# A change to a kernel

A Trainium2 kernel in raw Bass. Each change is traced through the code before it is run; then its result is given, and at the end why.

## The inputs

From the reference program:

~~~python
D_MODEL = 1024
BATCH = 1
SEQ = 256
DEPTH = 1
D_MIX = D_MODEL
D_A = D_MIX // 2
D_B = D_MIX - D_A
A_GROUPS = 8
A_GROUP_DIM = D_A // A_GROUPS
CHUNK = 128
B_HEADS = 8
HEAD_DIM = D_B // B_HEADS
DILATED_BRANCHES = ((128, 1), (512, 4), (2048, 16))
ROPE_THETA = 10000.0
D_IN = 2 * D_A + 3 * D_B
N_KEYS = 128
N_EXPERTS = N_KEYS * N_KEYS
PEER_HEADS = 8
PEER_TOPK = 16
D_KEY = 256
PEER_TOKEN_BLOCK = 128
EPS = 1e-6
DEPTH_2 = 2
CHUNK_2 = 64
QBLOCK = 128
HEAD_DIM_2 = 64
HEADS_A = 8
HEADS_B = 8
WIDTH_A = HEADS_A * HEAD_DIM_2
WIDTH_B = HEADS_B * HEAD_DIM_2
D_MIX_2 = WIDTH_A + WIDTH_B
IDX_HEADS = 8
IDX_DIM = 64
TOPK_MAX = 256
N_BUCKETS = 32
MAX_DISTANCE = 128
ALPHA = (2.0 * DEPTH_2) ** 0.25
DN_BETA = (8.0 * DEPTH_2) ** -0.25
LN_EPS = 1e-5
SPLIT_SIZES = (WIDTH_A, WIDTH_A, WIDTH_A, WIDTH_A,
               WIDTH_B, WIDTH_B, WIDTH_B, WIDTH_B,
               IDX_HEADS * IDX_DIM, IDX_DIM, IDX_HEADS)
N_IN = int(sum(SPLIT_SIZES))
def setup_inputs(seed=0):
    out = dict(first_inputs(seed))
    for name, value in second_inputs(seed + 1).items():
        if name != "x":
            out[name + "_2"] = value
    return out
def setup_inputs(seed=0):
    import zlib
    import numpy as np
    out = dict(_drawn_inputs(seed))
    spreads = {}
    factors = {'ln_v_g': 3.63,
     'ln_v_b': 3.498,
     'b_spatial': 3.227,
     'out_norm_a_g': 3.397,
     'out_norm_b_g': 3.49,
     'norm2_g': 3.085,
     'final_norm_g': 2.819,
     'rel_bias_2': 6.848}
    for name, (base, spread) in spreads.items():
        noise = np.random.default_rng([zlib.crc32(name.encode()), seed]).standard_normal(out[name].shape)
        drawn = base * np.exp(spread * noise) if base else spread * noise
        out[name] = __import__('jax').numpy.asarray(drawn.astype(out[name].dtype))
    for name, factor in factors.items():
        out[name] = (out[name] * factor).astype(out[name].dtype)
    return out
~~~

## The kernel

This version passes the check below. Parts that the changes do not touch are left out, as marked.

~~~python
import math
from contextlib import ExitStack
import numpy as np
import concourse.bass as bass
from concourse import mybir
F32 = mybir.dt.float32
F32R = mybir.dt.float32r
F16 = mybir.dt.float16
U32 = mybir.dt.uint32
ALU = mybir.AluOpType
ACT = mybir.ActivationFunctionType
AX = mybir.AxisListType
P = 128
T = 256
NB = T // P
D = 1024
KC = D // P
HD = 64
NH = 8
NK = 128
TOPK = 16
LAYERS = 2
EPS = 1e-6
LN_EPS = 1e-5
SCALE = HD ** -0.5
ALPHA = (2.0 * LAYERS) ** 0.25
BIG = 1e30
# ... lines 28 to 36 stand in the diff
GATE_PARTS = 2
GATE_SCALE = 2.0 ** 14
# ... lines 39 to 45 left out
def constants():
# ... lines 47 to 52 left out
    rows = lambda a: a.reshape(NB, P, -1).transpose(1, 0, 2).reshape(P, -1)
# ... lines 54 to 75 left out
    where, at = {}, 0
# ... lines 77 to 79 left out
    return where, np.concatenate([np.asarray(a, np.float32) for a in parts.values()], 1)
EARLY = 2 * NB * HD + NB * T + SPAN
U_IN = 0
U_OUT = U_IN + 20
U_QUERY = U_OUT + 8
U_PEER1 = U_QUERY + 16
U_AMID = U_PEER1 + U_AHEAD
U_DOWN = U_PEER1 + NK
U_LAYER = U_DOWN + NK
# ... lines 89 to 95 stand in the diff
def first_plan():
    before = {3: [("relative", 0)], 10: [("turned", 0)], 11: [("scores", 0)], 13: [("scores", 1), ("exps", 0)],
# ... lines 98 to 110 left out
LAYER_GROUPS = ["qI", "kI", "qA", "kA", "qB", "kB", "vB", "vA", "gA", "gB"]
def layer_plan():
    before = {6: [("turn_w", 0)], 7: [("index", 0), ("top", 0)], 9: [("index", 1)], 10: [("bias", 0)],
              14: [("stick_z", 0)], 15: [("stick_z", 1)], 16: [("top", 1), ("stick_exp", 0)], 17: [("stick_exp", 1)],
              18: [("stick_ln", 0)], 19: [("stick_ln", 1)],
              20: [("stick_sp", 0), ("stick_sp", 1)], 21: [("tail", 0)], 22: [("tail", 1)],
              23: [("tail_exp", 0), ("scores", 0)], 24: [("tail_exp", 1)], 25: [("exps", 0)],
              27: [("probs", 0), ("bias", 1)], 28: [("values", 0)], 29: [("scores", 1)],
# ... lines 119 to 121 left out
        for part in range(1 if name == "kI" else 4):
# ... lines 123 to 126 left out
def amid_after(quad):
    if quad == QUADS - 1:
        return AMID - 1
# ... lines 130 to 136 stand in the diff
    if g < G_QUERY:
        return U_OUT + 4 * (g - G_OUT + 1)
    if g < G_LAYER:
        return U_QUERY + 4 * (g - G_QUERY + 1)
    layer, j = divmod(g - G_LAYER, G_PER_LAYER)
# ... lines 142 to 148 stand in the diff
        sb = lambda name, shape, dt=F32: ctx.enter_context(nc.sbuf_tensor(name, shape, dt))
        psum = lambda name, shape: ctx.enter_context(nc.psum_tensor(name, shape, F32))
        sem = lambda name: ctx.enter_context(nc.semaphore(name))
        def home(first):
# ... lines 153 to 160 stand in the diff
        def const(name):
            first, n = where[name]
            return cst_early[:, first:first + n] if first < EARLY else cst[:, first - EARLY:first - EARLY + n]
        ident, iota, suffix, ones = const("ident"), const("iota"), const("suffix"), const("ones")
# ... lines 165 to 168 left out
        X = sb("X", [P, NB, D])
        home(192)
        XTh = sb("XTh", [P, KC, T], F32R)
        XTl = sb("XTl", [P, KC, T], F32R)
        gain = sb("gain", [P, 4, KC])
        RB = sb("RB", [P, T])
        GF = sb("GF", [KC, P])
# ... lines 176 to 178 left out
        ring = sb("ring", [P, SLOTS, UNIT])
        ringh = sb("ringh", [P, SLOTS, UNIT], F32R)
        ringl = sb("ringl", [P, SLOTS, UNIT], F32R)
# ... lines 182 to 184 left out
        lsum = sb("lsum", [P, NB, NH])
        rsum = sb("rsum", [P, NB, NH])
# ... lines 187 to 194 stand in the diff
        m8 = sb("m8", [P, 8])
        GP = sb("GP", [P, GATE_PARTS, T], F16)
        ln_eps = sb("ln_eps", [P, 1])
        at = [0]
        def place(n):
            v = flat[:, at[0]:at[0] + n]
            at[0] += n
            assert at[0] <= NK * T
            return v
        XN = place(2048).rearrange("p (b d) -> p b d", b=NB)
# ... lines 205 to 221 left out
        SM1 = place(2048).rearrange("p (h s) -> p h s", h=NH)
        assert at[0] <= 24576
# ... lines 224 to 230 stand in the diff
        CAND = WK.rearrange("p b n k -> p (b n k)").rearrange("p (b h k) -> p b h k", b=NB, h=NH)
        V16 = place(512).rearrange("p (b n k) -> p b n k", b=NB, n=2 * NH)
        IX = place(512).bitcast(U32).rearrange("p (b n k) -> p b n k", b=NB, n=2 * NH)
        IXF = place(512).rearrange("p (b n k) -> p b n k", b=NB, n=2 * NH)
        SC = place(256).rearrange("p (b h k) -> p b h k", b=NB, h=NH)
        CI = place(256).bitcast(U32).rearrange("p (b h k) -> p b h k", b=NB, h=NH)
# ... lines 237 to 242 stand in the diff
        KW, KD = place(256), PICKT[:, 2, :]
        TM = [place(1024).rearrange("p (b d) -> p b d", b=NB) for _ in range(4)]
        VAT, GAT, VBT, GBT = TM
# ... lines 246 to 255 left out
        XTF = XN.rearrange("p b d -> p (b d)").rearrange("p (c t) -> p c t", c=KC)
        W4 = psum("W4", [P, 4, 512])
        A4 = psum("A4", [P, 4, 512])
        IOTA, TG = A4[:, 0, 0:P], A4[:, 2:4, 0:T]
        CF = W4[:, 3, :].rearrange("p (a b h k) -> p a b h k", a=2, b=NB, h=NH)
        EQ = A4[:, :, :].rearrange("p b n -> p (b n)").rearrange("p (h k j) -> p h k j", h=NH, k=TOPK)
# ... lines 262 to 267 stand in the diff
        unit_used = sem("unit_used")
        rest_in = sem("rest_in")
# ... lines 270 to 273 left out
        dve_step, act_step = sem("dve_step"), sem("act_step")
        sq_done, sqrt_done, rows_ready = sem("sq_done"), sem("sqrt_done"), sem("rows_ready")
        tr_done, tr_act, tr_dve = sem("tr_done"), sem("tr_act"), sem("tr_dve")
# ... lines 277 to 281 left out
        gmax_ready, gexp_done, pick_ready, pickT_done, pickT_ready = (sem(n) for n in (
            "gmax_ready", "gexp_done", "pick_ready", "pickT_done", "pickT_ready"))
        u_gelu = sem("u_gelu")
# ... lines 285 to 292 stand in the diff
        rel_done, rel_out = sem("rel_done"), sem("rel_out")
        z_done, z_ready, z_ln, sp_ready, tail_done, tail_sub, stick_exp, stick_done = (sem(n) for n in (
# ... lines 295 to 301 left out
        hi_done, lo_done, tr_lo = sem("hi_done"), sem("lo_done"), sem("tr_lo")
# ... lines 303 to 306 left out
        hh_done, hl_done = sem("hh_done"), sem("hl_done")
# ... lines 308 to 310 left out
        def _(sp):
# ... lines 312 to 363 left out
        def _(pool):
# ... lines 365 to 369 left out
            def split_low(u):
                slot = u % SLOTS
                pool.wait_ge(hi_done, u + 1)
                pool.tensor_tensor(ringl[:, slot, :], ring[:, slot, :], ringh[:, slot, :].bitcast(F32), ALU.subtract)\
                    .then_inc(lo_done, 1)
            for u in range(U_PEER1):
                split_low(u)
                if u == 0:
                    pool.dma_start(cst_early, consts[:, 0:EARLY]).then_inc(small_in[0], 16)
                if u == SLOTS - 1:
                    pool.dma_start(LV, rows[:, 0:1024]).then_inc(small_in[2], 16)
                    pool.dma_start(bias_s[:], bsT).then_inc(small_in[3], 16)
                if u == 2 * SLOTS:
                    pool.dma_start(WST.rearrange("p g q -> p (g q)"), wsT).then_inc(wst_in, 16)
                    pool.dma_start(keysT.rearrange("p a k -> p (a k)"), skT).then_inc(wst_in, 16)
# ... lines 385 to 390 stand in the diff
                if u == 4 * SLOTS:
# ... lines 392 to 405 stand in the diff
            pool.wait_ge(lo_done, U_LAYER + SLOTS - 1)
            split_low(U_LAYER + SLOTS - 1)
            pool.wait_ge(skew_out, 16)
            pool.dma_start(BT, bass.AP(skewed.tensor, T - P - 1, [[TABLE, P], [SPAN, NH], [1, 3 * P]])).then_inc(bias_in, 16)
# ... lines 410 to 418 left out
        def _(pe):
# ... lines 420 to 424 left out
            def product(dst, stationary, moving, start, stop):
                passes = ((0, 0), (0, 1), (1, 0))
                for n, (a, b) in enumerate(passes):
                    last = pe.matmul(dst, stationary[a], moving[b], start=start and n == 0, stop=stop and n == 2,
                                     skip_group_check=True)
                return last
# ... lines 431 to 621 left out
                return last
# ... lines 623 to 634 stand in the diff
            def ahead(i, s):
                pe.wait_ge(lo_done, SLOTS * i + (U_PEER1 + s + 1))
                pe.wait_ge(u_gelu, SLOTS * i + (s + 1))
                up((U_PEER1 + s) % SLOTS, s)
# ... lines 639 to 641 left out
            pe.wait_ge(pick_ready, NB)
            for a in range(3):
# ... lines 644 to 649 stand in the diff
            for q in range(QUADS):
                if q < 2:
                    pe.wait_ge(u_gelu, SLOTS + U_AHEAD - 2 + q)
# ... lines 653 to 662 left out
                if j is not None:
                    if j == 0:
                        pe.wait_ge(u_gelu, SLOTS + U_AHEAD)
                    pe.wait_ge(lo_done, U_AMID + j + 1)
                    if j >= 2:
                        pe.wait_ge(amid_gelu, j - 1)
# ... lines 669 to 676 stand in the diff
            down((U_DOWN + 1) % SLOTS, 1)
            with pe.Fori(0, DOWN_TURNS) as i:
                for n in range(2, 8):
                    pe.wait_ge(lo_done, 6 * i + (U_DOWN + n + 1))
                    pe.wait_ge(hl_done, 6 * i + (n + 1))
                    down((U_DOWN + n) % SLOTS, n % 2)
            for n in range(6 * DOWN_TURNS + 2, NK):
                pe.wait_ge(lo_done, U_DOWN + n + 1)
                pe.wait_ge(hl_done, n + 1)
                down((U_DOWN + n) % SLOTS, n % 2, final=n == NK - 1)
                if n == TURN_AT:
# ... lines 688 to 695 stand in the diff
                if layer:
# ... lines 697 to 708 left out
                for step, arg in layer_plan():
                    r = NB * (layer + 1) + (arg if step in ("scores", "probs", "values") else 0)
                    keys = P * (arg + 1) if step in ("index", "scores") else 0
                    if step == "unit":
                        n, j, part = arg
# ... lines 714 to 723 left out
                        if LAYER_GROUPS[j] == "kI":
# ... lines 725 to 727 left out
                            for k in range(KC):
                                pe.matmul(A4[:, b0, 0:T], wh[:, k, :], XTh[:, k, :], start=k == 0, stop=False,
                                          skip_group_check=True)
# ... lines 731 to 859 left out
        def _(act):
            steps = [0]
            squares = [0]
            def step(ins):
                ins.then_inc(act_step, 1)
                steps[0] += 1
                act.wait_ge(act_step, steps[0])
# ... lines 867 to 968 left out
            act.dma_start(x_kept.rearrange("(b p) d -> p b d", p=P), X[:]).then_inc(x_saved, 16)
# ... lines 970 to 976 left out
            for tb in range(NB):
                act.wait_ge(keys_done, tb + 1)
                act.activation(SS[:, tb, 0:8, :].rearrange("p n k -> p (n k)"),
# ... lines 980 to 1007 stand in the diff
            def last_hots(quad):
# ... lines 1009 to 1012 left out
                act.wait_ge(hot_abs, (4 - HOTS_BY_VECTOR) * (quad + 1))
                hot = FIRST_HOT[:, quad % 2, HOTS_BY_VECTOR:4, :]
                act.activation(hot, hot, ACT.Relu, scale=-1.0, bias=1.0).then_inc(hot_act, 1)
            def copy_gates(quad):
                c = U_AHEAD + finished_before(quad)
                act.wait_ge(gate_dve, quad + 3)
                act.activation(H[:, c:NK, 4 * quad:4 * quad + 4],
                               W4[:, quad % 2, :].rearrange("p (t e) -> p e t", t=4)[:, c:NK, :],
                               ACT.Copy, scale=1.0 / GATE_SCALE).then_inc(gate_act, 1)
            act.nop().then_inc(gate_act, 2)
# ... lines 1023 to 1065 stand in the diff
                    act.wait_ge(unit_used, 6 * i + (U_DOWN + n + 1))
                    column_high(6 * i + (n + 2), n % 2)
                    next_high(6 * i + (U_DOWN + n + 1), 32 * i + 16 * (u // SLOTS + 1), u % SLOTS)
            step(act.activation(primer[:, 0:1], zeros[:, 0:1], ACT.Sqrt))
# ... lines 1070 to 1089 stand in the diff
                rms(tb, W4[:, 2 * tb:2 * tb + 2, :].rearrange("p a b -> p (a b)"), MIX[:, tb, :], D, 0)
            for layer in range(LAYERS):
# ... lines 1092 to 1096 left out
                for step_name, arg in layer_plan():
# ... lines 1098 to 1105 left out
                    elif step_name == "out":
# ... lines 1107 to 1120 left out
                        else:
                            for tb in range(NB):
                                scale = 1.0 if layer else stat[:, tb, 3:4]
# ... lines 1124 to 1169 left out
        def _(dve):
            steps = [0]
            roots = [0]
            def step(ins):
                ins.then_inc(dve_step, 1)
                steps[0] += 1
                dve.wait_ge(dve_step, steps[0])
# ... lines 1177 to 1286 left out
            for tb in range(NB):
# ... lines 1288 to 1297 left out
                dve.scalar_tensor_tensor(out=stat[:, tb, 1:2], in0=stat[:, tb, 4:5], scalar=1.0 / D, in1=stat[:, tb, 7:8],
                                         op0=ALU.mult, op1=ALU.add).then_inc(mean_in, 1)
                if tb:
                    dve.wait_ge(grp_free[G_OUT % 2], 2 * (G_OUT // 2 + 1))
                    dve.wait_ge(grp_free[(G_OUT + 1) % 2], 2 * ((G_OUT + 1) // 2 + 1))
                    dve.nop().then_inc(kept, NB)
# ... lines 1304 to 1309 stand in the diff
                dve.tensor_copy(QT[:, 4 * n + 2:4 * n + 4, :], A8[:, 4 * (g % 2) + 2:4 * (g % 2) + 4, :])\
                    .then_inc(grp_free[g % 2], 1)
            for tb in range(NB):
                dve.wait_ge(keys_done, tb + 1)
                dve.tensor_copy(SS[:, tb, 8:16, :].rearrange("p n k -> p (n k)"),
                                (W4, A4)[tb][:, 2:4, :].rearrange("p a b -> p (a b)")).then_inc(keys_dve, 1)
# ... lines 1316 to 1318 left out
            def top16(values, indices, src, work, n):
# ... lines 1320 to 1329 left out
                step(last)
# ... lines 1331 to 1337 stand in the diff
                pairs = V16[:, tb, :, :].rearrange("p (h a) k -> p h a k", a=2)
# ... lines 1339 to 1344 left out
                dve.tensor_tensor(PICK[:, 2, tb, :].rearrange("p (h k) -> p h k", h=NH), SC[:, tb, :, :],
                                  SC[:, tb, :, 0:1].broadcast_to([P, NH, TOPK]), ALU.subtract).then_inc(gmax_ready, 1)
# ... lines 1347 to 1350 left out
                for a in range(2):
                    step(dve.tensor_tensor(EQ, CF[:, a, tb, :, :].unsqueeze(3).broadcast_to([P, NH, TOPK, TOPK]),
                                           iota[:, 0:TOPK].unsqueeze(1).unsqueeze(1).broadcast_to([P, NH, TOPK, TOPK]),
# ... lines 1354 to 1373 stand in the diff
                first, s = 4 * quad, quad % 2
# ... lines 1375 to 1384 left out
            def apply_gates(quad):
                c = U_AHEAD + finished_before(quad)
                if c > U_AHEAD:
                    dve.wait_ge(col_done, c - U_AHEAD)
                h = H[:, 0:c, 4 * quad:4 * quad + 4]
# ... lines 1390 to 1398 stand in the diff
                    .then_inc(col_done, 1)
# ... lines 1400 to 1403 left out
            dve.wait_ge(u_gelu, SLOTS + U_AHEAD)
            for q in range(QUADS):
                dve.wait_ge(gate_done, q + 1)
# ... lines 1407 to 1422 stand in the diff
            column_low(0, 0)
            column_low(1, 1)
            finish_amid(AMID - 1)
# ... lines 1426 to 1442 stand in the diff
                    dve.wait_ge(tr_act, high_seen[0] + at + 1)
                    ins = dve.scalar_tensor_tensor(out=XTl[:, c, :], in0=XTF[:, c, :], scalar=gain[:, 3, c:c + 1],
                                                   in1=XTh[:, c, :].bitcast(F32), op0=ALU.mult, op1=ALU.subtract)
# ... lines 1446 to 1459 stand in the diff
            for tb in range(NB):
# ... lines 1461 to 1463 left out
            for tb in range(NB):
                dve.wait_ge(v_back, tb + 1)
                dve.scalar_tensor_tensor(out=X[:, tb, :], in0=W4[:, 2 * tb:2 * tb + 2, :].rearrange("p a b -> p (a b)"),
                                         scalar=stat[:, tb, 3:4], in1=FG, op0=ALU.mult, op1=ALU.mult).then_inc(x_back, 1)
            dve.wait_ge(x_back, NB)
            for layer in range(LAYERS):
# ... lines 1470 to 1581 left out
                def add_half(tb, half):
                    g = g0 + 10 + half
                    c = slice(half * 512, (half + 1) * 512)
                    dve.scalar_tensor_tensor(out=X[:, tb, c], in0=X[:, tb, c], scalar=ALPHA,
                                             in1=A4[:, 2 * (g % 2) + tb, :], op0=ALU.mult, op1=ALU.add,
                                             accum_out=stat[:, tb, 8 + half:9 + half]).then_inc(grp_free[g % 2], 1)
# ... lines 1588 to 1611 left out
def kernel(**inputs):
# ... lines 1613 to 1618 left out
    w2 = a["w_in_2"]
    starts = [4096, 0, 512, 2048, 2560, 3072, 1024, 1536, 3584]
    host = {
        "x": a["x"],
# ... lines 1623 to 1629 stand in the diff
        "w_in": _groups(a["w_in"][0], 5),
# ... lines 1631 to 1636 stand in the diff
                            for w in w2]),
        "w2_wi": _np.stack([w[:, 4672:4680].reshape(KC, P, NH).transpose(1, 0, 2) for w in w2], 1).reshape(P, -1),
        "w_out2": _np.stack([_groups(w, 2) for w in a["w_out_2"]]),
# ... lines 1640 to 1654 left out
~~~

## The check

Each version is built for the chip and then run in the instruction-level simulator with its race detector on. The run must end, and the outputs must be finite and agree with the reference within bounds. A version can fail by a data race, a semaphore race, a deadlock, NaN or inf, wrong values, a read of memory that it has not written, or a refusal by the build. The simulator fills memory that was never written with NaN and refuses most reads of bytes that still belong to an earlier tile.

## Change 1, to the kernel above

~~~diff
--- before.py
+++ after.py
@@ -28,9 +28,13 @@
 GONE = 3e38
 SLOTS = 3
 UNIT = 1024
-U_AHEAD = 66
-BEFORE_PICKS = U_AHEAD - 2 * SLOTS
-QUADS = T // 4
+TD = 224
+TS = T - TD
+HP_END = 2 * TD + TS
+U_AHEAD = 75
+BEFORE_PICKS = 39
+LOWS_BY_POOL = 42
+QUADS = TD // 4
 AMID = NK - U_AHEAD
 FIRST_AMID = 1
 DOWN_TURNS = 20
@@ -89,7 +93,15 @@
 UNITS_PER_LAYER = 9 * 4 + 1 + 8
 U_KI = [U_LAYER + layer * UNITS_PER_LAYER + 4 for layer in range(LAYERS)]
 TURN_AT = 6 * DOWN_TURNS + 2
+FOLD_AT = TURN_AT + 2
 FIRST_CHUNKS = [4, 5, 6, 7, 0, 1, 2, 3]
+FIRST_COLUMN = [7, 6, 0, 1, 3, 5, 2, 4]
+PICK_ORDER = (1, 0)
+GROUPS = P // TS
+GATHERS = NK // GROUPS
+GATHER_SLOTS = 3
+DOTS_AT_ONCE = 3
+DOTS_AHEAD = DOTS_AT_ONCE + (U_AHEAD - LOWS_BY_POOL) // 2
 G_OUT, G_QUERY, G_LAYER, G_PER_LAYER = 5, 7, 11, 12
 FIRST_GROUPS = ["q", "k", "v", "v_a", "u_a"]
 FIRST_COLUMNS = (2, 3, 4, 1, 0)
@@ -130,7 +142,21 @@
     j = quad - FIRST_AMID
     return j if 0 <= j < AMID - 1 else None
 def finished_before(quad):
-    return max(0, quad - FIRST_AMID - 1)
+    return min(max(0, quad - FIRST_AMID - 1), AMID - 1)
+def gated_before(j):
+    return TD if j == AMID - 1 else 4 * min(FIRST_AMID + j + 2, QUADS)
+def dot_after(quad):
+    k, r = divmod(quad - 2, 4)
+    return DOTS_AHEAD + k if r == 0 and k >= 0 and DOTS_AHEAD + k < GATHERS else None
+def gathered_after(n):
+    if n < 2:
+        return DOTS_AHEAD + n + 1
+    k, r = divmod(n - 6, 4)
+    g = DOTS_AHEAD + GATHER_SLOTS + k
+    return g if r == 0 and k >= 0 and g < GATHERS + GATHER_SLOTS else None
+def added_after(col):
+    k, r = divmod(col, 3)
+    return GATHERS + k if r == 2 and k < GATHERS else None
 def units_through(g):
     if g < G_OUT:
         return U_IN + 4 * (g + 1)
@@ -142,7 +168,7 @@
     return U_LAYER + layer * UNITS_PER_LAYER + (4 if j == 0 else 4 * j + 1)
 def seat(h):
     return (h % 2) * (NH // 2) + h // 2
-def program(nc, x, consts, cols, rows, wsT, bsT, skT, w_in, w_out, w_query, exp_u, exp_v, w2, w2_ki, w2_wi, w_out2,
+def program(nc, x, consts, cols, rows, wsT, bsT, skT, w_in, w_out, w_query, exp_u, exp_u_rows, exp_v, w2, w2_ki, w2_wi, w_out2,
             lng2, rel_bias, scratch, skewed, x_kept, out):
     where, _ = constants()
     with ExitStack() as ctx:
@@ -153,8 +179,8 @@
             n = (first - (nc.sbuf_base + 31) // 32 * 32) % 512
             if n:
                 sb(f"gap{nc.sbuf_base}", [P, n // 4])
-        H = sb("H", [P, NK, T])
-        flat = H[:, :, :].rearrange("p a b -> p (a b)")
+        flat = sb("H", [P, NK * T])
+        H = flat[:, 0:NK * TD].rearrange("p (a t) -> p a t", t=TD)
         n_const = sum(n for _, n in where.values())
         cst = sb("cst", [P, n_const - EARLY])
         cst_early = flat[:, 24576:24576 + EARLY]
@@ -187,8 +213,7 @@
         PICKT = sb("PICKT", [P, 3, T])
         gs = sb("gs", [P, NB, 2, NH])
         home(192)
-        Hh = sb("Hh", [P, 2, T], F32R)
-        Hl = sb("Hl", [P, 2, T], F32R)
+        HP = sb("HP", [P, 2, 512], F32R)
         WI = sb("WI", [P, NB, NH])
         zeros = sb("zeros", [P, P])
         primer = sb("primer", [P, 1])
@@ -224,7 +249,7 @@
         halves = X[:, :, :].rearrange("p b d -> p (b d)").bitcast(F16)
         FIRST_HOT = halves[:, 0:2 * 4 * P].rearrange("p (s n e) -> p s n e", s=2, n=4)
         GATED_HOT = halves[:, 2 * 4 * P:2 * 4 * P * (1 + GATE_PARTS)].rearrange("p (s n a e) -> p s n a e", s=2, n=4, a=GATE_PARTS)
-        at[0] = U_AHEAD * T
+        at[0] = 60 * TD
         QT = place(4096).rearrange("p (n t) -> p n t", n=2 * NH)
         SS = place(4096).rearrange("p (b n k) -> p b n k", b=NB, n=2 * NH)
         WK = place(4096).rearrange("p (b n k) -> p b n k", b=NB, n=2 * NH)
@@ -237,6 +262,15 @@
         CH = IX.rearrange("p b (a h) k -> p a b h k", a=2)
         PICK = place(768).rearrange("p (a b n) -> p a b n", a=3, b=NB)
         CWK = QT.rearrange("p n t -> p (n t)").rearrange("p (b h k) -> p b h k", b=NB, h=NH)
+        assert at[0] <= NK * TD
+        at[0] = NK * TD
+        GATHERED = [place(D) for _ in range(GATHER_SLOTS)]
+        XB = place(D)
+        ACC = XB
+        GAIN_ROW = GATHERED[0]
+        E = GATHERED[2].bitcast(U32)[:, 0:P]
+        IDX = RB[:, 0:32].bitcast(U32)
+        ZD, GQ, GA, SEL = (RB[:, 32 * n:32 * n + 32] for n in range(1, 5))
         at[0] = shared_end
         FT = [place(1024).rearrange("p (c t) -> p c t", c=4) for _ in range(5)]
         QIT, QAT, KAT, QBT, KBT = FT
@@ -262,6 +296,7 @@
         SECOND = A4[:, 0, 0:P].rearrange("p (h k) -> p h k", h=NH)
         W8 = W4[:, :, :].rearrange("p b (c t) -> p (b c) t", c=2)
         A8 = A4[:, :, :].rearrange("p b (c t) -> p (b c) t", c=2)
+        DOWN = [W4[:, 0, :], W4[:, 1, :], W4[:, 2, :], W4[:, 3, :], A4[:, 2, :], A4[:, 3, :], A4[:, 0, :], A4[:, 1, :]]
         const_in = sem("const_in")
         small_in = [sem(f"small_in{n}") for n in range(4)]
         slot_in = [sem(f"slot_in{n}") for n in range(SLOTS)]
@@ -285,8 +320,11 @@
         hot_ready, gate_done, gate_act, gate_dve = sem("hot_ready"), sem("gate_done"), sem("gate_act"), sem("gate_dve")
         hot_act, hot_abs = sem("hot_act"), sem("hot_abs")
         col_done = sem("col_done")
-        h_final, xt_done, xt_kept, v_done, v_back, end_gain = (sem(n) for n in (
-            "h_final", "xt_done", "xt_kept", "v_done", "v_back", "end_gain"))
+        h_final, xt_kept, v_done, v_back, end_gain = (sem(n) for n in ("h_final", "xt_kept", "v_done", "v_back", "end_gain"))
+        row_in, xb_set, xb_in, idx_set, idx_in, gq_in, zd_gelu = (sem(n) for n in (
+            "row_in", "xb_set", "xb_in", "idx_set", "idx_in", "gq_in", "zd_gelu"))
+        gath_in = [sem(f"gath_in{n}") for n in range(GATHER_SLOTS)]
+        gath_used = sem("gath_used")
         r1_ready, pair_done = sem("r1_ready"), sem("pair_done")
         r_ready, rb_done, rb_ready, x_back = sem("r_ready"), sem("rb_done"), sem("rb_ready"), sem("x_back")
         end_turned, end_kept = sem("end_turned"), sem("end_kept")
@@ -385,6 +423,11 @@
                     pool.dma_start(GF[:], bass.AP(rows.tensor, D, [[P, KC], [1, P]])).then_inc(end_gain, 16)
                 if u == 3 * SLOTS:
                     pool.dma_start(cst[:, P:], consts[:, EARLY + P:]).then_inc(rest_in, 16)
+                    pool.dma_start(GAIN_ROW[P - TS:P, :], rows[P - TS:P, 2048:3072]).then_inc(row_in, 16)
+                if u == U_QUERY + 2 * SLOTS:
+                    pool.wait_ge(xb_set, 1)
+                    for q in range(GROUPS - 1):
+                        pool.dma_start(XB[q * TS:(q + 1) * TS, :], XB[P - TS:P, :]).then_inc(xb_in, 16)
                 if u == SLOTS:
                     pool.wait_ge(rel_out, 1)
                     pool.dma_start(scratch, relrow[0:NH, :]).then_inc(bias_out, 16)
@@ -392,14 +435,40 @@
                     pool.wait_ge(bias_out, 16)
                     pool.dma_start(bass.AP(skewed.tensor, 0, [[TABLE + 1, P], [1, TABLE]]),
                                    bass.AP(scratch.tensor, 0, [[0, P], [1, TABLE]])).then_inc(skew_out, 16)
-            with pool.Fori(0, NK // SLOTS) as i:
-                for s in range(SLOTS):
-                    slot = (U_PEER1 + s) % SLOTS
-                    pool.wait_ge(hi_done, SLOTS * i + (U_PEER1 + s + 1))
-                    pool.tensor_tensor(ringl[:, slot, :], ring[:, slot, :], ringh[:, slot, :].bitcast(F32), ALU.subtract)\
-                        .then_inc(lo_done, 1)
-            for u in range(U_PEER1 + NK // SLOTS * SLOTS, U_DOWN + SLOTS):
+            def gather(g):
+                if g >= GATHER_SLOTS:
+                    pool.wait_ge(gath_used, g - GATHER_SLOTS + 1)
+                table = exp_u_rows if g < GATHERS else exp_v.rearrange("a b d -> (a b) d")
+                j = g % GATHERS
+                pool.indirect_dma_start(GATHERED[g % GATHER_SLOTS], None, table,
+                                        bass.IndirectOffsetOnAxis(IDX[:, j:j + 1], axis=0))\
+                    .then_inc(gath_in[g % GATHER_SLOTS], 16)
+            for u in range(U_PEER1, U_PEER1 + LOWS_BY_POOL):
                 split_low(u)
+                if u == U_PEER1 + LOWS_BY_POOL - 12:
+                    pool.wait_ge(idx_set, 1)
+                    for q in range(GROUPS):
+                        pool.dma_start(IDX[q * TS:(q + 1) * TS, :], E[P - TS:P, q * GATHERS:(q + 1) * GATHERS])\
+                            .then_inc(idx_in, 16)
+                if u == U_PEER1 + LOWS_BY_POOL - 8:
+                    pool.wait_ge(idx_in, 16 * GROUPS)
+                    pool.wait_ge(xb_in, 16 * (GROUPS - 1))
+                    for g in range(GATHER_SLOTS):
+                        gather(g)
+            pool.wait_ge(pick_ready, NB)
+            for q in range(GROUPS):
+                pool.dma_start(GQ[q * TS:(q + 1) * TS, :], PICK[P - TS:P, 2, 1, q * GATHERS:(q + 1) * GATHERS])\
+                    .then_inc(gq_in, 16)
+            for g in range(GATHER_SLOTS, DOTS_AHEAD + 1):
+                gather(g)
+            pool.wait_ge(lo_done, U_AMID)
+            for u in range(U_AMID, U_DOWN + SLOTS):
+                split_low(u)
+                g = gathered_after(u - U_AMID)
+                if g is not None:
+                    gather(g)
+            for g in range(GATHERS + GATHER_SLOTS, 2 * GATHERS):
+                gather(g)
             pool.wait_ge(unit_used, U_LAYER)
             pool.dma_start(FG, rows[:, 1024:2048]).then_inc(ln_in, 16)
             pool.dma_start(LNW, lng2[0]).then_inc(ln_in, 16)
@@ -623,12 +692,14 @@
             def up(slot, bank):
                 up_part(slot, W4[:, bank, 0:T], range(KC)).then_inc(unit_used, 1)
             def down(slot, part, first=False, final=False):
-                for m in FIRST_CHUNKS if final else range(KC):
+                for m in FIRST_CHUNKS if final else FIRST_COLUMN if first else range(KC):
                     f = slice(m * P, (m + 1) * P)
-                    if first and m == 4:
+                    if first and m == 2:
                         pe.wait_ge(col_done, AMID)
-                    last = product(A8[:, m, :], (ringh[:, slot, f], ringl[:, slot, f]), (Hh[:, part, :], Hl[:, part, :]),
-                                   first and m % 2 == 0, final and m % 2 == 1)
+                    pe.matmul(DOWN[m][:, 0:2 * TD], ringh[:, slot, f], HP[:, part, 0:2 * TD], start=first, stop=False,
+                              skip_group_check=True)
+                    last = pe.matmul(DOWN[m][:, TD:HP_END], ringl[:, slot, f], HP[:, part, TD:HP_END], start=False, stop=final,
+                                     skip_group_check=True)
                     if final and m in FIRST_CHUNKS[1:-1:2]:
                         last.then_inc(pair_done, 1)
                 last.then_inc(unit_used, 1)
@@ -644,6 +715,8 @@
                 for tb in range(NB):
                     last = pe.transpose(A8[:, a, tb * P:(tb + 1) * P], PICK[:, a, tb, :], ident)
             last.then_inc(pickT_done, 1)
+            pe.wait_ge(end_gain, 16)
+            pe.transpose(A8[:, 4, 0:KC], GF[:], ident[0:KC, 0:KC]).then_inc(end_turned, 1)
             for s in range(SLOTS):
                 ahead(U_AHEAD // SLOTS - 1, s)
             pe.wait_ge(pickT_ready, 1)
@@ -669,8 +742,6 @@
                     up((U_AMID + j) % SLOTS, 2 + j % 2)
             pe.wait_ge(lo_done, U_DOWN + 1)
             pe.wait_ge(hl_done, 1)
-            pe.wait_ge(end_gain, 16)
-            pe.transpose(W4[:, 0, 0:KC], GF[:], ident[0:KC, 0:KC]).then_inc(end_turned, 1)
             down(U_DOWN % SLOTS, 0, first=True)
             pe.wait_ge(lo_done, U_DOWN + 2)
             pe.wait_ge(hl_done, 2)
@@ -688,8 +759,13 @@
                     pe.wait_ge(x_in, 32)
                     for c in range(KC):
                         for tb in range(NB):
-                            last = pe.transpose(W8[:, c, tb * P:(tb + 1) * P], X[:, tb, c * P:(c + 1) * P], ident)
-                    last.then_inc(xt_done, 1)
+                            pe.matmul(DOWN[c][:, TD + tb * P:TD + (tb + 1) * P], X[:, tb, c * P:(c + 1) * P], ident,
+                                      start=False, stop=False, skip_group_check=True)
+                if n == FOLD_AT:
+                    pe.wait_ge(gath_used, 2 * GATHERS)
+                    for c in range(KC):
+                        pe.matmul(DOWN[c][:, 2 * TD:HP_END], ACC[:, c * P:(c + 1) * P], SEL, start=False, stop=False,
+                                  skip_group_check=True)
             unit[0] = U_LAYER
             grp[0] = G_LAYER
             for layer in range(LAYERS):
@@ -980,28 +1056,32 @@
                                (W4, A4)[tb][:, 0:2, :].rearrange("p a b -> p (a b)"), ACT.Copy).then_inc(keys_act, 1)
             act.nop().then_inc(u_gelu, SLOTS)
             step(act.activation(primer[:, 0:1], zeros[:, 0:1], ACT.Gelu_apprx_tanh))
-            def ahead_high(i, s):
-                slot = (U_PEER1 + s) % SLOTS
-                act.wait_ge(slot_in[slot], 16 * i + 16 * ((U_PEER1 + s) // SLOTS + 2))
-                act.activation(ringh[:, slot, :], ring[:, slot, :], ACT.Copy).then_inc(hi_done, 1)
-            def ahead_gelu(i, s):
-                act.activation(H[:, bass.ds(SLOTS * i + s, 1), :].rearrange("p a t -> p (a t)"), W4[:, s, 0:T],
+            def ahead_high(i, col):
+                u = U_PEER1 + col
+                act.wait_ge(slot_in[u % SLOTS], 16 * i + 16 * (u // SLOTS + 2))
+                act.activation(ringh[:, u % SLOTS, :], ring[:, u % SLOTS, :], ACT.Copy).then_inc(hi_done, 1)
+            def ahead_gelu(i, col):
+                act.activation(H[:, bass.ds(SLOTS * i + col, 1), :].rearrange("p a t -> p (a t)"), W4[:, col % SLOTS, 0:TD],
                                ACT.Gelu_apprx_tanh).then_inc(u_gelu, 1)
-            def ahead(i, s):
-                act.wait_ge(unit_used, SLOTS * i + (U_PEER1 + s + 1))
-                ahead_high(i, s)
-                ahead_gelu(i, s)
+            def ahead(i, col):
+                act.wait_ge(unit_used, SLOTS * i + (U_PEER1 + col + 1))
+                ahead_high(i, col)
+                ahead_gelu(i, col)
+            act.activation(HP[:, :, 2 * TD:HP_END], zeros[:, 0:TS].unsqueeze(1).broadcast_to([P, 2, TS]), ACT.Copy)
             with act.Fori(0, BEFORE_PICKS // SLOTS) as i:
                 for s in range(SLOTS):
                     ahead(i, s)
-            for tb in range(NB):
-                act.wait_ge(gmax_ready, tb + 1)
+            for n, tb in enumerate(PICK_ORDER):
+                act.wait_ge(gmax_ready, n + 1)
                 act.activation(PICK[:, 2, tb, :], PICK[:, 2, tb, :], ACT.Exp).then_inc(gexp_done, 1)
-            for s in range(SLOTS):
-                ahead(BEFORE_PICKS // SLOTS, s)
+            with act.Fori(0, (U_AHEAD - BEFORE_PICKS) // SLOTS - 1) as i:
+                for s in range(SLOTS):
+                    ahead(i, BEFORE_PICKS + s)
             act.wait_ge(pickT_done, 1)
             act.activation(PICKT[:, 0:2, :].rearrange("p a t -> p (a t)"), A8[:, 0:2, :].rearrange("p a t -> p (a t)"), ACT.Copy)\
                 .then_inc(pickT_ready, 1)
+            act.wait_ge(end_turned, 1)
+            act.activation(gain[:, 3, :], A8[:, 4, 0:KC], ACT.Copy).then_inc(end_kept, 1)
             act.wait_ge(rest_in, 16)
             act.wait_ge(pickT_ready, 1)
             act.activation(IOTA, iota, ACT.Copy).then_inc(iota_set, 1)
@@ -1023,43 +1103,45 @@
             act.wait_ge(x_saved, 16)
             def column_high(col, part):
                 act.wait_ge(h_final, col + 1)
-                act.activation(Hh[:, part, :], H[:, bass.ds(col, 1), :].rearrange("p a t -> p (a t)"), ACT.Copy)\
+                act.activation(HP[:, part, TD:2 * TD], H[:, bass.ds(col, 1), :].rearrange("p a t -> p (a t)"), ACT.Copy)\
                     .then_inc(hh_done, 1)
             def next_high(unit, slot_count, slot):
                 act.wait_ge(unit_used, unit)
                 act.wait_ge(slot_in[slot], slot_count)
                 act.activation(ringh[:, slot, :], ring[:, slot, :], ACT.Copy).then_inc(hi_done, 1)
-            ahead(BEFORE_PICKS // SLOTS + 1, 0)
+            ahead(0, U_AHEAD - 3)
             last_hots(0)
-            ahead(BEFORE_PICKS // SLOTS + 1, 1)
+            ahead(0, U_AHEAD - 2)
             last_hots(1)
             act.wait_ge(unit_used, U_PEER1 + U_AHEAD)
-            ahead_gelu(BEFORE_PICKS // SLOTS + 1, 2)
-            ahead_high(BEFORE_PICKS // SLOTS + 1, 2)
+            ahead_gelu(0, U_AHEAD - 1)
+            ahead_high(0, U_AHEAD - 1)
+            act.wait_ge(gq_in, 16 * GROUPS)
             for q in range(QUADS):
                 act.wait_ge(gate_done, q + 1)
                 if q + 2 < QUADS:
                     last_hots(q + 2)
                 copy_gates(q)
+                if q == QUADS - 4:
+                    act.wait_ge(gath_used, GATHERS)
+                    act.activation(ZD, ZD, ACT.Gelu_apprx_tanh).then_inc(zd_gelu, 1)
                 if q == QUADS - 1:
                     column_high(0, 0)
                     column_high(1, 1)
                 j = amid_after(q)
                 if j is not None:
-                    gated = 4 * min(FIRST_AMID + j + 2, QUADS)
+                    gated = gated_before(j)
                     act.wait_ge(unit_used, U_AMID + j + 1)
                     if j >= 2:
                         act.wait_ge(col_done, j - 1)
-                    if gated < T:
-                        act.activation(H[:, U_AHEAD + j, gated:T], W4[:, 2 + j % 2, gated:T], ACT.Gelu_apprx_tanh)\
+                    if gated < TD:
+                        act.activation(H[:, U_AHEAD + j, gated:TD], W4[:, 2 + j % 2, gated:TD], ACT.Gelu_apprx_tanh)\
                             .then_inc(rest_gelu, 1)
                     act.activation(TG[:, j % 2, 0:gated], W4[:, 2 + j % 2, 0:gated], ACT.Gelu_apprx_tanh)\
                         .then_inc(amid_gelu, 1)
                     u = U_AMID + j + SLOTS
                     next_high(u - SLOTS + 1, 16 * (u // SLOTS + 1), u % SLOTS)
             act.dma_start(X[:], x_kept.rearrange("(b p) d -> p b d", p=P)).then_inc(x_in, 16)
-            act.wait_ge(end_turned, 1)
-            act.activation(gain[:, 3, :], W4[:, 0, 0:KC], ACT.Copy).then_inc(end_kept, 1)
             with act.Fori(0, DOWN_TURNS) as i:
                 for n in range(6):
                     u = U_DOWN + n + SLOTS
@@ -1070,20 +1152,27 @@
             for n in range(6 * DOWN_TURNS, NK - 1):
                 u = U_DOWN + n + SLOTS
                 act.wait_ge(unit_used, U_DOWN + n + 1)
-                if TURN_AT < n <= TURN_AT + 4:
-                    b = n - TURN_AT - 1
-                    act.wait_ge(xt_done, 1)
-                    act.wait_ge(hl_done, KC)
-                    act.activation(XTF[:, 2 * b:2 * b + 2, :], W8[:, 2 * b:2 * b + 2, :], ACT.Copy).then_inc(xt_kept, 1)
+                if n == TURN_AT:
+                    act.wait_ge(hl_done, -(-KC * T // TD))
+                    act.activation(XTF[:, :, TD:T], zeros[:, 0:TS].unsqueeze(1).broadcast_to([P, KC, TS]), ACT.Copy)
                 if n + 2 < NK:
                     column_high(n + 2, n % 2)
                 next_high(U_DOWN + n + 1, 16 * (u // SLOTS + 1), u % SLOTS)
             split[0] = U_LAYER + SLOTS - 1
             act.wait_ge(end_kept, 1)
-            for at, c in enumerate(FIRST_CHUNKS):
-                act.wait_ge(v_done, at + 1)
-                act.activation(XTh[:, c, :], XTF[:, c, :], ACT.Copy, scale=gain[:, 3, c:c + 1]).then_inc(tr_act, 1)
-                if at == 3:
+            for p in range(KC // 2 + 1):
+                if p < KC // 2 - 1:
+                    act.wait_ge(pair_done, p + 1)
+                elif p == KC // 2 - 1:
+                    act.wait_ge(unit_used, U_LAYER)
+                for c in FIRST_CHUNKS[2 * p:2 * p + 2]:
+                    act.activation(XTF[:, c, 0:TD], DOWN[c][:, 0:TD], ACT.Copy).then_inc(xt_kept, 1)
+                if p:
+                    for at in range(2 * p - 2, 2 * p):
+                        c = FIRST_CHUNKS[at]
+                        act.wait_ge(v_done, at + 1)
+                        act.activation(XTh[:, c, :], XTF[:, c, :], ACT.Copy, scale=gain[:, 3, c:c + 1]).then_inc(tr_act, 1)
+                if p == KC // 2 - 1:
                     split_high(U_LAYER + SLOTS)
             for tb in range(NB):
                 act.wait_ge(v_back, tb + 1)
@@ -1304,6 +1393,9 @@
                 r = inverse_root(tb, 0)
                 dve.tensor_scalar(XN[:, tb, :], X[:, tb, :], r, None, ALU.mult).then_inc(rows_ready, 1)
             transposed_low(3, 1)
+            dve.wait_ge(row_in, 16)
+            dve.tensor_tensor(XB[P - TS:P, :], XN[P - TS:P, 1, :], GAIN_ROW[P - TS:P, :], ALU.mult).then_inc(xb_set, 1)
+            dve.tensor_reduce(SEL, ident.rearrange("p (q i) -> p i q", q=GROUPS), AX.X, ALU.add)
             for n in range(4):
                 g = G_QUERY + n
                 dve.wait_ge(unit_used, units_through(g))
@@ -1331,7 +1423,7 @@
                 for k in range(n):
                     last = dve.max_index(indices(k)[:, 8:16], values(k)[:, 8:16], work(k))
                 step(last)
-            for tb in range(NB):
+            for tb in PICK_ORDER:
                 top16(lambda n: V16[:, tb, n, :], lambda n: IX[:, tb, n, :], lambda n: SS[:, tb, n, :],
                       lambda n: WK[:, tb, n, :], 2 * NH)
                 dve.tensor_copy(IXF[:, tb, :, :], IX[:, tb, :, :])
@@ -1354,20 +1446,42 @@
                                            ALU.is_equal))
                     step(dve.tensor_tensor(EQ, EQ, idx[:, :, a, :].unsqueeze(2).broadcast_to([P, NH, TOPK, TOPK]), ALU.mult))
                     step(dve.tensor_reduce(PICK[:, a, tb, :], EQ.rearrange("p h k j -> p (h k) j"), AX.X, ALU.add))
-            for tb in range(NB):
-                dve.wait_ge(gexp_done, tb + 1)
+                if tb:
+                    dve.scalar_tensor_tensor(out=E[P - TS:P, :], in0=PICK[P - TS:P, 0, tb, :], scalar=float(NK),
+                                             in1=PICK[P - TS:P, 1, tb, :], op0=ALU.mult, op1=ALU.add).then_inc(idx_set, 1)
+            def dot(g):
+                dve.wait_ge(gath_in[g % GATHER_SLOTS], 16 * (g // GATHER_SLOTS + 1))
+                rows_in = GATHERED[g % GATHER_SLOTS]
+                dve.scalar_tensor_tensor(out=rows_in, in0=rows_in, scalar=1.0, in1=XB, op0=ALU.mult, op1=ALU.mult,
+                                         accum_out=ZD[:, g:g + 1]).then_inc(gath_used, 1)
+            dve.wait_ge(xb_in, 16 * (GROUPS - 1))
+            for g in range(DOTS_AT_ONCE):
+                dot(g)
+            for n, tb in enumerate(PICK_ORDER):
+                dve.wait_ge(gexp_done, n + 1)
                 gk = PICK[:, 2, tb, :].rearrange("p (h k) -> p h k", h=NH)
                 step(dve.tensor_reduce(gs[:, tb, 0, :], gk, AX.X, ALU.add))
                 step(dve.reciprocal(gs[:, tb, 1, :], gs[:, tb, 0, :]))
                 dve.tensor_tensor(gk, gk, gs[:, tb, 1, :].unsqueeze(2).broadcast_to([P, NH, TOPK]), ALU.mult)\
                     .then_inc(pick_ready, 1)
-            dve.wait_ge(pickT_done, 1)
-            for a in range(GATE_PARTS):
-                scale = 1.0 if a else GATE_SCALE
-                step(dve.tensor_scalar(GP[:, a, :], A8[:, 2, :], scale, None, ALU.mult))
-                if a + 1 < GATE_PARTS:
-                    step(dve.scalar_tensor_tensor(out=A8[:, 2, :], in0=A8[:, 2, :], scalar=scale, in1=GP[:, a, :],
-                                                  op0=ALU.mult, op1=ALU.subtract))
+            def gates_split():
+                dve.wait_ge(pickT_done, 1)
+                for a in range(GATE_PARTS):
+                    scale = 1.0 if a else GATE_SCALE
+                    step(dve.tensor_scalar(GP[:, a, :], A8[:, 2, :], scale, None, ALU.mult))
+                    if a + 1 < GATE_PARTS:
+                        step(dve.scalar_tensor_tensor(out=A8[:, 2, :], in0=A8[:, 2, :], scalar=scale, in1=GP[:, a, :],
+                                                      op0=ALU.mult, op1=ALU.subtract))
+            dve.wait_ge(lo_done, U_PEER1 + LOWS_BY_POOL)
+            for u in range(U_PEER1 + LOWS_BY_POOL, U_AMID):
+                dve.wait_ge(hi_done, u + 1)
+                dve.tensor_tensor(ringl[:, u % SLOTS, :], ring[:, u % SLOTS, :], ringh[:, u % SLOTS, :].bitcast(F32),
+                                  ALU.subtract).then_inc(lo_done, 1)
+                n = u - U_PEER1 - LOWS_BY_POOL
+                if n % 2:
+                    dot(DOTS_AT_ONCE + n // 2)
+                if u == U_AMID - SLOTS:
+                    gates_split()
             dve.wait_ge(pickT_ready, 1)
             dve.nop().then_inc(gate_dve, 2)
             def hots(quad):
@@ -1390,9 +1504,9 @@
                 dve.scalar_tensor_tensor(out=h, in0=W4[:, quad % 2, :].rearrange("p (t e) -> p e t", t=4)[:, 0:c, :],
                                          scalar=1.0 / GATE_SCALE, in1=h, op0=ALU.mult, op1=ALU.mult).then_inc(gate_dve, 1)
             def finish_amid(j):
-                col, gated = U_AHEAD + j, 4 * min(FIRST_AMID + j + 2, QUADS)
+                col, gated = U_AHEAD + j, gated_before(j)
                 dve.wait_ge(amid_gelu, j + 1)
-                if gated < T:
+                if gated < TD:
                     dve.wait_ge(rest_gelu, j + 1)
                 dve.wait_ge(gate_act, 2 + gated // 4)
                 dve.tensor_tensor(H[:, col, 0:gated], TG[:, j % 2, 0:gated], H[:, col, 0:gated], ALU.mult)\
@@ -1407,16 +1521,31 @@
                 apply_gates(q)
                 if q + 2 < QUADS:
                     hots(q + 2)
-                if FIRST_AMID < q < QUADS - 1:
+                if FIRST_AMID < q < FIRST_AMID + AMID:
                     finish_amid(q - FIRST_AMID - 1)
+                if dot_after(q) is not None:
+                    dot(dot_after(q))
+                if q == QUADS - 2:
+                    dve.wait_ge(zd_gelu, 1)
+                    dve.wait_ge(gq_in, 16 * GROUPS)
+                    dve.tensor_tensor(GA, ZD, GQ, ALU.mult)
             def next_low(unit, slot):
                 dve.wait_ge(hi_done, unit)
                 dve.tensor_tensor(ringl[:, slot, :], ring[:, slot, :], ringh[:, slot, :].bitcast(F32), ALU.subtract)\
                     .then_inc(lo_done, 1)
             def column_low(col, part):
                 dve.wait_ge(hh_done, col + 1)
-                dve.tensor_tensor(Hl[:, part, :], H[:, bass.ds(col, 1), :].rearrange("p a t -> p (a t)"),
-                                  Hh[:, part, :].bitcast(F32), ALU.subtract).then_inc(hl_done, 1)
+                dve.tensor_tensor(HP[:, part, 0:TD], H[:, col, :], HP[:, part, TD:2 * TD].bitcast(F32), ALU.subtract)\
+                    .then_inc(hl_done, 1)
+            def add_gathered(g):
+                dve.wait_ge(gath_in[g % GATHER_SLOTS], 16 * (g // GATHER_SLOTS + 1))
+                dve.wait_ge(gath_used, g)
+                rows_in, gate = GATHERED[g % GATHER_SLOTS], GA[:, g - GATHERS:g - GATHERS + 1]
+                if g == GATHERS:
+                    dve.tensor_scalar(ACC, rows_in, gate, None, ALU.mult).then_inc(gath_used, 1)
+                else:
+                    dve.scalar_tensor_tensor(out=ACC, in0=rows_in, scalar=gate, in1=ACC, op0=ALU.mult, op1=ALU.add)\
+                        .then_inc(gath_used, 1)
             dve.wait_ge(gate_dve, 2 + QUADS)
             dve.wait_ge(col_done, AMID - 1)
             dve.nop().then_inc(h_final, NK - 1)
@@ -1426,17 +1555,14 @@
             dve.wait_ge(col_done, AMID)
             dve.nop().then_inc(h_final, 1)
             dve.wait_ge(lo_done, U_DOWN + SLOTS)
-            with dve.Fori(0, DOWN_TURNS) as i:
-                for n in range(6):
-                    u = U_DOWN + n + SLOTS
-                    column_low(6 * i + (n + 2), n % 2)
-                    next_low(6 * i + (u + 1), u % SLOTS)
-            for n in range(6 * DOWN_TURNS, NK):
+            for n in range(NK):
                 u = U_DOWN + n + SLOTS
                 if n + 2 < NK:
                     column_low(n + 2, n % 2)
                 if u < U_LAYER + 1:
                     next_low(u + 1, u % SLOTS)
+                if added_after(n) is not None:
+                    add_gathered(added_after(n))
             dve.wait_ge(end_kept, 1)
             def first_low(chunks):
                 for at, c in enumerate(chunks):
@@ -1446,14 +1572,11 @@
                     if c % 2:
                         ins.then_inc(tr_lo, 1)
                 high_seen[0] += len(chunks)
-            dve.wait_ge(xt_kept, 4)
             for p in range(KC // 2 + 1):
-                if p < KC // 2 - 1:
-                    dve.wait_ge(pair_done, p + 1)
-                else:
-                    dve.wait_ge(unit_used, U_LAYER)
-                for c in FIRST_CHUNKS[2 * p:2 * p + 2]:
-                    dve.tensor_tensor(XTF[:, c, :], A8[:, c, :], XTF[:, c, :], ALU.add).then_inc(v_done, 1)
+                for at in range(2 * p, min(2 * p + 2, KC)):
+                    c = FIRST_CHUNKS[at]
+                    dve.wait_ge(xt_kept, at + 1)
+                    dve.tensor_tensor(XTF[:, c, :], DOWN[c][:, TD:HP_END], XTF[:, c, :], ALU.add).then_inc(v_done, 1)
                 if p:
                     first_low(FIRST_CHUNKS[2 * p - 2:2 * p])
             next_low(U_LAYER + 2, (U_LAYER + 1) % SLOTS)
@@ -1623,7 +1746,8 @@
         "consts": constants()[1],
         "cols": _np.concatenate([columns(a["norm1_g"][0]), columns(a["norm2_g"][0]),
                                  columns(_np.concatenate([a["out_norm_a_g"][0], a["out_norm_b_g"][0]]))], 1),
-        "rows": _np.broadcast_to(_np.concatenate([a["ln_v_g"][0], a["ln_v_b"][0], a["final_norm_g"]]), (P, 2048)),
+        "rows": _np.broadcast_to(_np.concatenate([a["ln_v_g"][0], a["ln_v_b"][0], a["final_norm_g"], a["norm2_g"][0]]),
+                                 (P, 3072)),
         "wsT": a["w_spatial"][0].transpose(2, 0, 1).reshape(P, NH * P),
         "bsT": a["b_spatial"][0].T,
         "skT": a["sub_keys"][0].transpose(2, 0, 1).reshape(P, 2 * NK),
@@ -1631,6 +1755,7 @@
         "w_out": _groups(a["w_out"][0], 2),
         "w_query": _groups(a["w_query"][0], 4),
         "exp_u": a["expert_u"][0].reshape(NK, NK, KC, P).transpose(1, 3, 2, 0).reshape(NK, P, KC * P),
+        "exp_u_rows": a["expert_u"][0],
         "exp_v": a["expert_v"][0].reshape(NK, NK, D),
         "w2": _np.stack([_groups(_np.concatenate([w[:, s:s + 512] for s in starts], 1), 9) for w in w2]),
         "w2_ki": _np.stack([_np.concatenate([w[:, 4608:4672]] * 2, 1).reshape(KC, P, P).transpose(1, 0, 2).reshape(P, UNIT)
~~~

### Trace

1. Hunks in order.
- Constants: TD=224, TS=32, HP_END=480, U_AHEAD=75, QUADS=56, AMID=53, GROUPS=4, GATHERS=32, DOTS_AHEAD=3+33//2=19, FOLD_AT=124. Units: U_QUERY=28, U_PEER1=44, U_AMID=119, U_DOWN=172, U_LAYER=300.
- Schedule helpers `gated_before`, `dot_after`, `gathered_after`, `added_after`.
- `H` becomes a pitch-224 view of `flat`; `HP` [P,2,512] replaces `Hh`/`Hl`; `QT` onward moves to 60*TD; GATHERED, XB/ACC, E, GAIN_ROW sit above 28672; IDX, ZD, GQ, GA, SEL alias `RB`; `DOWN` takes all eight banks.
- Pool: new DMAs, gathers, splits of units 44..85 and 119..174.
- PE: new `down`, GF transpose moved to `A8[:, 4]`, X and ACC folded by matmul.
- ACT: reshaped ahead loops, HP zeroing, ZD gelu, XTF copies.
- DVE: XB, SEL, E, `dot`, splits of 86..118, GA, `add_gathered`, final add.
- Host: `rows` widened, `exp_u_rows`.

2. Space. Two [P,2,256] tiles become one [P,2,512], the same 4 KiB. The region from 13440 holds 3×4096+3×512+2×256+768 = 15104 as printed and ends at 28544 ≤ 28672. GATHERED and XB end at 28672+4096 = 32768, exactly NK*T.

3. Do gelu writes into H land on QT while it is live? QT spans 13440..17536, H columns 60..78. ACT writes column 60 well after its Exp waits on `gmax_ready` 1 and 2, which follow both CWK/top16 passes on DVE. Columns up to 74 end at 16800, below SS at 17536, so PICK (27776 onward) is hit only by `copy_gates` columns 124..127. ACT's `act.wait_ge(gq_in, 16 * GROUPS)` precedes the q loop and orders the GQ DMA's read of PICK ahead of them.

4. E aliases GATHERED[2]. DVE writes it (`idx_set`), pool waits `idx_set`, issues the IDX DMAs, then waits `idx_in` 64 before gather(2) overwrites it. GAIN_ROW in GATHERED[0] is read before `xb_set`, which pool waited on at u=34. Both are ordered.

5. Gather counts. Pool issues 0..2, then 3..19, then n=0,1 give 20, 21; n=6,10,… give 22+k up to g=34 at n=54 (n runs to 55). The tail issues 35..63. DVE dots: 0..2, then odd n of 0..32 give 3..18, then `dot_after` q=2,6,…,50 give 19..31. Adds: col=2,5,…,95 give 32..63. `gath_used` reaches 64, matching PE's `2 * GATHERS`. Each slot semaphore has one DMA in flight, since gather(g) waits `gath_used` g−2.

6. Cycle between pool's gathers and DVE's splits? Pool finishes unit 85, waits `pick_ready` 2, which DVE gives after dots 0..2 (gathers issued at u=78). DVE then waits `lo_done` 86, already met. gather(19) needs `gath_used` 17, dot 16 at n=27. Gather 22 at unit 125 needs dot(19) at q=2; unit 119+j is consumed after quad j+1, so q=2 needs only units 119, 120. Gather 34 at unit 173 needs dot 31 at q=50. Gather 35 follows split 174, which releases DVE's `lo_done` 175 wait. No cycle appears. ACT at q=52 waits `gath_used` 32 (q=50 on DVE); DVE at q=54 waits `zd_gelu`.

7. `lo_done` has two producers. DVE waits 86 before its first increment; pool waits 119 before resuming; DVE waits 175 before `next_low`. The hand-offs are exclusive.

8. ACT at BEFORE_PICKS=39 waits `gmax_ready` 2. ACT has by then issued highs through unit 44+38+3=85, so pool reaches u=74, 78 and 85. DVE's second gmax does not depend on pool. The second Fori covers 11×3 columns 39..71, then 72, 73, 74 follow; `slot_in` count 16*(u//3+2) with u=116 matches unit 119.

9. Banks at `down(first=True)`. Order 7,6,0,1,3,5,2,4 gives A4[1], A4[0], W4[0], W4[1], W4[3], A4[3], then the `col_done` 53 wait, then W4[2], A4[2]. The last amid j=52 uses W4[2] and TG[0]=A4[2], both behind the wait. j=51 uses W4[3], A4[3]; `hl_done` 1 follows DVE's `col_done` 52 wait, so those are free. W4[0], W4[1] and IOTA in A4[0] are released through `gate_dve` 58 and `gate_act` on ACT before `column_high(0, 0)`. Accumulation: `start=first` clears each whole bank and writes 0:448; the second matmul adds on 224:448 and overwrites 448:480 with zeros from HP. X enters at 224:480, the fold at 448:480. The sum hi·lo + hi·hi + lo·hi is preserved by the final add.

10. GF transpose into `A8[:, 4, 0:KC]`, bank A4[2]. EQ spans all of A4, last read before `pick_ready` 2, which PE waits on. ACT reads it after `end_turned`; `gates_split` works on A8[:,2], bank A4[1]. TG later writes A4[2] from ACT, after ACT's waits on `hot_abs` in `last_hots`, which follow that read. This closes.

11. New instructions with no increment, and their same-engine or cross-engine readers.
- `dve.tensor_reduce(SEL, …)`: read by PE at FOLD_AT after `gath_used` 64, a later DVE increment. It writes `RB[:, 128:160]` after `transposed_low(3, 1)` and the XB op; whether that helper or the PE still reads RB is in left-out lines.
- HP zeroing on ACT: PE reads it after `hl_done`, chained through later ACT increments.
- XTF[:, :, 224:256] zeroing: written by ACT at n=122, read by DVE after `xt_kept`, a later ACT increment. `hl_done` ≥ 10 covers 2240 floats of H, if XN starts at flat 0 as `at = [0]` shows.
- `dve.tensor_tensor(GA, ZD, GQ, ALU.mult)` has no increment. Its reader is `add_gathered(32)`, which takes GA as a pointer scalar. Between them DVE waits `gate_dve` 58, which includes `apply_gates(55)` issued after the GA write, so a completed later DVE instruction stands in between. The Trainium skill, VectorE page, states that a semaphore or an intervening op removes the stale read.

12. XB read by `dot` and then overwritten as ACC: `add_gathered(32)` waits `gath_used` 32. `dot` writes GATHERED in place, and gather(g+3) waits on its increment. E's inputs are `step`ped reduces. XB's first op reads XN right after `transposed_low(3, 1)`, whose waits are left out; `rows_ready` is presumably consumed there, which the printed lines do not show.

13. End phase banks. ACT reads DOWN[c][0:224], then DVE reads DOWN[c][224:480] after `xt_kept` at+1, so the same bank is not shared. Final order 4,5 | 6,7 | 0,1 | 2,3: `pair_done` fires at m=5,7,1 and `unit_used` 300 for the last pair. DVE's add reads XTF[c] after ACT's write. The removed `xt_done` wait has no remaining consumer.

14. Operands. The XB op has both SBUF inputs at partition 96. `dot` and `add_gathered` start at 0. E is a uint32 output of exact values below 16384. Plain fp32 matmuls for X and ACC have SBUF operands. The Trainium skill does not say whether an ACT Copy from a broadcast fp32 source into float32r is refused. `finish_amid` runs j=0..51 at q=2..53 plus j=52, totalling 53; `rest_gelu` fires for j ≤ 51, where gated ≤ 216.

15. Weighing. No printed line shows a certain fault; counts, hand-offs and banks close. Possible faults, in order: the unsynchronised SEL write into RB against unseen RB readers, then a build refusal on a new operand. The riskiest new access is the first `down` into W4[2]/A4[2], closed by `pe.wait_ge(col_done, AMID)` at m == 2. The forecast is a pass, with a data race as the main alternative.

Verdict before the run: it passes the check (chance of passing: 57 in 100).

### Result

The version passed the check.

## Why change 1 passed

A near version failed with a data race:

~~~text
PsumBankConflict: PSUM bank conflict (core 0): DVE READ(A4) and the earlier PE WRITE(A4) both use PSUM bank 5, partitions 0-31, and nothing orders them: the earlier instruction is PE instruction #2666 and engine DVE is only synchronized with PE instructions through #2665.
Prior Instruction I-2376 :  PE Matmult wait:S[end_gain]>=16 out=[dt.float32@A4_set+768:[[2048, 128], [1, 8]]] in=[dt.float32@cst_set:[[1408, 8], [1, 8]], dt.float32@GF_set:[[128, 8], [1, 128]]] start_tensor_calc=True stop_tensor_calc=True is_transpose=True tile_size=(32, 128) tile_position=(0, 0)  update:S[end_turned]++1
[cut]
~~~

From that version to this one:

~~~diff
--- before.py
+++ after.py
@@ -717,5 +717,5 @@
             last.then_inc(pickT_done, 1)
             pe.wait_ge(end_gain, 16)
-            pe.transpose(A8[:, 3, 0:KC], GF[:], ident[0:KC, 0:KC]).then_inc(end_turned, 1)
+            pe.transpose(A8[:, 4, 0:KC], GF[:], ident[0:KC, 0:KC]).then_inc(end_turned, 1)
             for s in range(SLOTS):
                 ahead(U_AHEAD // SLOTS - 1, s)
@@ -1082,5 +1082,5 @@
                 .then_inc(pickT_ready, 1)
             act.wait_ge(end_turned, 1)
-            act.activation(gain[:, 3, :], A8[:, 3, 0:KC], ACT.Copy).then_inc(end_kept, 1)
+            act.activation(gain[:, 3, :], A8[:, 4, 0:KC], ACT.Copy).then_inc(end_kept, 1)
             act.wait_ge(rest_in, 16)
             act.wait_ge(pickT_ready, 1)
~~~

The easiest place to break is the GF transpose, which this change moves to just after `last.then_inc(pickT_done, 1)`. `A8` splits each A4 bank in two, so `A8[:, 2]` and `A8[:, 3]` share A4[1], while `A8[:, 4]` lies in A4[2].

The near version wrote `A8[:, 3, 0:KC]`. The message shows `A4_set+768`, which is 3×256, in A4[1], and calls it bank 5. The DVE reader is not printed, but it is likely `dve.tensor_scalar(GP[:, a, :], A8[:, 2, :], ...)` in `gates_split`. The only PE semaphore that function waits on is `pickT_done`, which fires on the PE instruction just before the transpose. This fits "synchronized with PE instructions through #2665" against #2666.

The deciding rule comes from the Trainium skill, page "PSUM — Partial Sum Buffer": two engines in one bank and quadrant collide even on disjoint columns. The message applies the same rule.

With `A8[:, 4, 0:KC]` the write is in neither A4[1], which DVE reads, nor A4[0], which ACT reads after `pickT_done`. The earlier EQ reads of A4[2] end before `pe.wait_ge(pick_ready, NB)`, and ACT's copy waits on `end_turned`. The kernel before the change wrote this transpose into `W4[:, 0, 0:KC]` after `pe.wait_ge(hl_done, 1)`. A chip run of either version: not run.

The trace in hindsight. Step 10 decided it: it placed `A8[:, 4]` in A4[2] and `gates_split` in A4[1], the separation the near version lacked. Step 15 named the first `down` as riskiest instead.

Step 3 is false in "PICK (27776 onward) is hit only by `copy_gates` columns 124..127": PICK spans 27776..28544, and column 123 runs 27552..27776, so 124..127 holds, but `finish_amid` (j=49..52), the rest gelu (j=49..51, columns 124..126) and `apply_gates` (columns 124..126, once `c` exceeds 124) also write there. Those follow the same `gq_in` wait on ACT.

Steps 11 and 12 rested on left-out lines, and step 14 left the broadcast Copy open. The pass settles, for the simulator, the SEL write into `RB`, the XN read and the broadcast Copy into `HP`.

To carry over. When a PE write into PSUM is moved to just after a semaphore increment, map its view slice to a physical bank and check that no engine released by that increment reads or writes the same bank and quadrant, even on other columns, without being ordered after the moved write, as ACT's copy is here by `end_turned`.
